# A change to a kernel

A Trainium2 kernel in Tile. Each change is traced through the code before it is run; then its result is given, and at the end why.

## The inputs

From the reference program:

~~~python
D_MODEL = 1024
BATCH = 1
SEQ = 256
DEPTH = 1
ML_HEADS = 4
ML_DQK = 128
ML_DV = 256
CONV_K = 4
RET_HEADS = 4
RET_DQK = 128
RET_DV = 256
ROPE_BASE = 10000.0
CHUNK = 128
N_EXPERTS = 32
TOP_K = 4
D_EXPERT = D_MODEL
SWIGLU_LIMIT = 7.0
SWIGLU_ALPHA = 1.702
EXPERT_BLOCK = 256
EPS = 1e-5
ML_QK_W = ML_HEADS * ML_DQK
ML_V_W = ML_HEADS * ML_DV
RET_QK_W = RET_HEADS * RET_DQK
RET_V_W = RET_HEADS * RET_DV
IN_SIZES = (2 * ML_QK_W, ML_V_W, ML_V_W, 2 * ML_HEADS, RET_QK_W, RET_QK_W, RET_V_W, RET_V_W, D_MODEL, D_MODEL)
D_IN = sum(IN_SIZES)
kernel_name = "hybrid_mlstm_retention_moe_adaln"
_drawn_inputs = setup_inputs
def setup_inputs(seed: int = 0) -> dict:
    key = jax.random.key(seed)
    ks = jax.random.split(key, 24)
    D, L, E, F = D_MODEL, DEPTH, N_EXPERTS, D_EXPERT
    nrm = lambda k, shape, s: jax.random.normal(k, shape, jnp.float32) * s
    x = nrm(ks[0], (BATCH, SEQ, D), 1.0)
    c = nrm(ks[1], (BATCH, D), 1.0)
    offsets = jax.random.randint(ks[2], (BATCH, 1), 0, 1024, dtype=jnp.int32)
    positions = offsets + jnp.arange(SEQ, dtype=jnp.int32)[None, :]
    b_i = -1.0 + nrm(ks[8], (L, ML_HEADS), 0.1)
    b_f = jnp.linspace(3.0, 6.0, ML_HEADS, dtype=jnp.float32)[None, :] + nrm(ks[9], (L, ML_HEADS), 0.1)
    return {
        "x": x,
        "c": c,
        "positions": positions,
        "w_ada": nrm(ks[3], (L, D, 6 * D), 0.5 * D ** -0.5),
        "b_ada": nrm(ks[4], (L, 6 * D), 0.02),
        "norm_mix_g": 1.0 + nrm(ks[5], (L, D), 0.02),
        "w_in": nrm(ks[6], (L, D, D_IN), D ** -0.5),
        "conv_w": nrm(ks[7], (L, CONV_K, 2 * ML_QK_W), CONV_K ** -0.5),
        "conv_b": nrm(ks[10], (L, 2 * ML_QK_W), 0.02),
        "b_if": jnp.concatenate([b_i, b_f], axis=-1),
        "ml_norm_g": 1.0 + nrm(ks[11], (L, ML_V_W), 0.02),
        "ret_norm_g": 1.0 + nrm(ks[12], (L, RET_V_W), 0.02),
        "w_branch_ml": nrm(ks[13], (L, ML_V_W, D), ML_V_W ** -0.5),
        "w_branch_ret": nrm(ks[14], (L, RET_V_W, D), RET_V_W ** -0.5),
        "w_out": nrm(ks[15], (L, D, D), D ** -0.5),
        "norm_ffn_g": 1.0 + nrm(ks[16], (L, D), 0.02),
        "w_router": nrm(ks[17], (L, D, E), D ** -0.5),
        "b_router": nrm(ks[18], (L, E), 0.01),
        "w_gate_up": nrm(ks[19], (L, E, D, 2 * F), D ** -0.5),
        "b_gate_up": nrm(ks[20], (L, E, 2 * F), 0.02),
        "w_down": nrm(ks[21], (L, E, F, D), F ** -0.5),
        "b_down": nrm(ks[22], (L, E, D), 0.02),
        "norm_final_g": 1.0 + nrm(ks[23], (D,), 0.02),
    }
def setup_inputs(seed=0):
    import zlib
    import numpy as np
    out = dict(_drawn_inputs(seed))
    spreads = {}
    factors = {'norm_mix_g': 7.214,
     'conv_b': 64.0,
     'ml_norm_g': 64.0,
     'ret_norm_g': 8.0,
     'norm_ffn_g': 13.699,
     'b_router': 28.898,
     'b_gate_up': 31.96,
     'b_down': 64.0,
     'norm_final_g': 8.572,
     'conv_w': 4.174}
    for name, (base, spread) in spreads.items():
        noise = np.random.default_rng([zlib.crc32(name.encode()), seed]).standard_normal(out[name].shape)
        drawn = base * np.exp(spread * noise) if base else spread * noise
        out[name] = __import__('jax').numpy.asarray(drawn.astype(out[name].dtype))
    for name, factor in factors.items():
        out[name] = (out[name] * factor).astype(out[name].dtype)
    return out
~~~

## The kernel

This version passes the check below. Parts that the changes do not touch are left out, as marked.

~~~python
import math
from contextlib import ExitStack
import numpy as np
import concourse.bass as bass
import concourse.tile as tile
from concourse import mybir
from concourse.bass import ds
from concourse._compat import with_exitstack
F32 = mybir.dt.float32
F32R = mybir.dt.float32r
BF16 = mybir.dt.bfloat16
I32 = mybir.dt.int32
U32 = mybir.dt.uint32
AF = mybir.ActivationFunctionType
OP = mybir.AluOpType
AX = mybir.AxisListType
PSUM = bass.MemoryType.PSUM
D = 1024
T = 256
# ... lines 20 to 22 left out
E = 32
K = 4
CAP = 64
EPS = 1e-5
QS = DK ** -0.5
BIG = 3.0e38
ALPHA = 1.702
LIMIT = 7.0
TAIL = ((0, 256), (256, 384), (384, 512))
def const_a(c):
    p = np.arange(128)
    ident = np.eye(128, dtype=np.float32)
# ... lines 35 to 41 stand in the diff
    rel = s[None, :] - s[:, None]
    causal = np.where(rel >= 0, 0.0, -1e30)
    decay = np.where(rel[:, None, :] >= 0, np.exp(lg[None, :, None] * np.maximum(rel, 0.0)[:, None, :]), 0.0) * QS
    kdec = np.exp(lg[None, :] * (127.0 - s)[:, None]) * QS
    qdec = np.broadcast_to(np.exp(lg[:, None] * (s + 1.0)[None, :])[None], (128, H, 128))
    inv = np.broadcast_to(10000.0 ** (-np.arange(64) / 64.0), (128, 64))
    parts = [causal, decay.reshape(128, -1), kdec, qdec.reshape(128, -1), inv]
    return np.ascontiguousarray(np.concatenate(parts, axis=1).astype(np.float32))
def rsqrt(nc, dst, v, t):
# ... lines 51 to 54 left out
    nc.vector.tensor_scalar(t, t, -0.5, 1.5, op0=OP.mult, op1=OP.add)
    nc.vector.tensor_mul(dst, dst, t)
class Weight:
    def __init__(self, tiles, dim=1):
        self.tiles, self.dim = tiles, dim
    def __getitem__(self, at):
        at = list(at) + [slice(None)] * (3 - len(at))
        i = at[self.dim]
        size = (8, 512)[self.dim - 1] // 2
        n, off = divmod(i if isinstance(i, int) else i.start, size)
        at[self.dim] = off if isinstance(i, int) else slice(off, off + i.stop - i.start)
        assert isinstance(i, int) or off + i.stop - i.start <= size
        return self.tiles[n][tuple(at)]
class Pieces:
    def __init__(self, tiles, cuts):
        self.tiles, self.cuts = tiles, cuts
    def __getitem__(self, at):
        _, k, cs = at
        n, off = divmod(8 * cs.start, 2048)
        width = cs.stop - cs.start
        assert (cs.start, cs.stop) in self.cuts and off + 8 * width <= 2048
        off += k * width
        return self.tiles[n].rearrange("p a b -> p (a b)")[:, off:off + width]
@with_exitstack
def block(ctx, tc, I, out, dbg=None):
    nc = tc.nc
    pe, dve, act, pool, sp = nc.tensor, nc.vector, nc.scalar, nc.gpsimd, nc.sync
    dbg = dbg or (lambda name, ap: None)
    cst = ctx.enter_context(tc.tile_pool(name="cst", bufs=1))
    big = ctx.enter_context(tc.tile_pool(name="big", bufs=1))
    def sb(pool_, shape, name, dt=F32, tag=None, bufs=None):
        return pool_.tile(shape, dt, name=name, tag=tag or name, bufs=bufs)
    def f32v(ap):
        return ap.bitcast(F32)
# ... lines 89 to 95 left out
    def place(tags, name, dim=1, pool_=big, cuts=((0, 512),)):
# ... lines 97 to 101 left out
        tiles = [region(tag, half, name + h, pool_=pool_) for tag, h in zip(tags, "ab")]
        return Weight(tiles, dim) if len(cuts) == 1 else Pieces(tiles, cuts)
    def oldest():
        return sorted(ready, key=lambda t: (ready[t], t))[:2]
    def flat(t):
        return t.rearrange("p a b -> p (a b)")
    def wslot(src, name, dim=1):
        w = place(oldest(), name, dim)
        for i, t in enumerate(w.tiles):
# ... lines 111 to 120 stand in the diff
    posm = sb(cst, [128, 2, E], "posm")
    lg = sb(cst, [128, 2, E + 4], "lg")
    pool.memset(lg, BIG)
    negm = sb(cst, [128, 2], "negm")
    mask = sb(cst, [128, 2, E], "mask", BF16)
    wm = sb(cst, [128, 2, E], "wm")
    wmT = sb(cst, [E, T], "wmT")
    rc = sb(cst, [128, 2], "rc")
    cols = sb(cst, [128, 128], "cols")
    nb = sb(cst, [1, E + 1], "nb", I32)
    fsc = sb(cst, [128, 8], "fsc")
    fsh = sb(cst, [128, 8], "fsh")
    gf = sb(cst, [128, D], "gf")
    ss = sb(cst, [128, 6, 2], "ss")
    blocks_of = lambda name: (lambda *i: (lambda h: I[name][(*i, h)]))
    ada, win = blocks_of("ada"), blocks_of("win")
    BADA, GMIX, GFFN, CW, CB, GML, GRET, GFIN = 0, 48, 56, 64, 96, 104, 112, 120
    def row_of(col8, dst, name, psum):
        for hf in range(2):
            p = psum(f"{name}{hf}")
            for q in range(4):
                k = hf * 4 + q
                pe.transpose(p[:, q * 128:(q + 1) * 128], col8[:, k:k + 1].to_broadcast([128, 128]), ident)
            act.activation(dst[:, hf * 512:(hf + 1) * 512], p, AF.Copy)
    ps = ctx.enter_context(tc.tile_pool(name="ps", bufs=2, space=PSUM))
    mm, tr, at = (lambda name, tag=tag, bufs=bufs: ps.tile([128, 512], F32, name=name, tag=tag, bufs=bufs)
                  for tag, bufs in (("mm", 4), ("tr", 2), ("at", 2)))
    def row_sum(row, z):
# ... lines 149 to 161 stand in the diff
        wt = mctx.enter_context(tc.tile_pool(name="wt", bufs=4))
        y = region("U6a", [128, 2, D], "y")
        U6b = region("U6b", [128, 2048], "U6b")
        ring = [0]
        def t2(name):
            ring[0] += 1
            i = ring[0] % 3 * 512
            return U6b[:, i:i + 512]
        wada = {}
        def load_ada(j, tag, q):
            if j not in wada:
                wada[j] = place(["U2a", "U1b"] if j == 1 else [tag + "a", tag + "b"], f"wada{j}", 2)
            for i in range(2):
                cs = slice(i * 1024, (i + 1) * 1024)
                sp.dma_start(flat(wada[j].tiles[q])[:, cs], ada(j)(q)[:, cs])
        wfirst = [place([f"W{z}a", f"W{z}b"], f"wfirst{z}") for z in range(3)]
        def load_first(z, s):
            h, cs = s // 2, slice(s % 2 * 1024, (s % 2 + 1) * 1024)
            sp.dma_start(flat(wfirst[z].tiles[h])[:, cs], win(z)(h)[:, cs])
        sp.dma_start(ca, I["const_a"])
# ... lines 182 to 185 left out
        sp.dma_start(rv, I["rows"])
        for t in range(2):
            sp.dma_start(x[:, t], I["x"][0, t * 128:(t + 1) * 128])
# ... lines 189 to 201 left out
        for i, z in enumerate((3, 0, 1, 2)):
# ... lines 203 to 207 left out
        def ada_cols(j, part, rhs, c0=0, n=4):
            p2 = tr(f"adac{j}{c0}")
            for q in range(n):
                pe.matmul(p2[:, q:q + 1], part[:, q * 128:(q + 1) * 128], rhs, start=True, stop=True)
            i = 4 * j + c0
            dve.tensor_add(mod[:, i:i + n], p2[:, :n], cols[:, BADA + i:BADA + i + n])
        def ada_mm(j, tag, q):
            p = tr(f"ada{j}{q}")
# ... lines 216 to 220 left out
            part = t2(f"part{j}{q}")
            dve.tensor_copy(part[:, :128], p[:, :128])
            act.activation(part[:, 128:256], p[:, 128:256], AF.Copy)
            return lambda: ada_cols(j, part, quad, 2 * q, 2)
        def row_seed(dst, off):
            pool.memset(dst, 0.0)
            sp.dma_start(dst[0:1], I["b_ada"][:, off:off + D])
        def ada_dve(js):
            for j in js:
                w = wslot(ada(j), f"wada{j}")
                row = {4: gm, 5: gm, 10: gf, 11: gf}.get(j)
                if row is not None:
                    part = row[:, (j % 2) * 512:(j % 2 + 1) * 512]
                else:
                    part = U6b[:, 1536:2048]
                for k in range(8):
                    if k or row is not None:
                        dve.scalar_tensor_tensor(part, w[:, k], csil[:, k:k + 1], part, op0=OP.mult, op1=OP.add)
# ... lines 239 to 276 left out
        def products1(o, k, part, a, i=0):
# ... lines 278 to 283 left out
        def products(o, w, name, a, row=None, cs=slice(0, 512)):
            n = cs.stop - cs.start
            per = 512 // n
            for q in range(0, 8, per):
# ... lines 288 to 290 left out
                part = split(wq, f"{name}q{q}")
# ... lines 292 to 298 left out
        def productsT(o, k, part):
            wh, wl = part
            for b in range(4):
                dst = o[b // 2][:, (b % 2) * 256:(b % 2 + 1) * 256]
                cs = slice(b * 128, (b + 1) * 128)
# ... lines 304 to 318 left out
        def modulated(k):
            hf = hfs[k % 3]
# ... lines 321 to 342 left out
        held = {}
# ... lines 344 to 358 left out
        def conv(z):
            cv = {}
            def taps(b):
                o = oqk[z]
                src = o[b // 2][:, (b % 2) * 256:(b % 2 + 1) * 256]
                return z * 4 + b, src, lambda j: cols[:, CW + j * 8 + z * 4 + b:CW + j * 8 + z * 4 + b + 1]
            for b in range(6):
                if b < 4:
                    c8, src, tap = taps(b)
# ... lines 368 to 371 left out
                if 0 < b < 5:
                    c8, src, tap = taps(b - 1)
# ... lines 374 to 377 left out
        def gate_weights():
            step = lambda part, q: wifs[:, part, q * 32:q * 32 + 288].rearrange("p (k c) -> p k c", c=36)[:, :, 0:4]
# ... lines 380 to 413 left out
        def gates():
# ... lines 415 to 435 left out
            for c in range(2):
                cs = slice(c * 128, (c + 1) * 128)
# ... lines 438 to 459 left out
        def weights_of_scores():
# ... lines 461 to 483 left out
            for c in range(2):
                cs = slice(c * 128, (c + 1) * 128)
# ... lines 486 to 526 left out
        def projections():
            names = ("v1", "rqk0", "rqk1", "rv0")
            parts = {}
# ... lines 530 to 543 left out
        with tc.manual_schedule(engines=engines):
# ... lines 545 to 593 left out
            for s in range(4):
# ... lines 595 to 609 left out
                else:
                    p2.append(split(wv0[:, ks[1]:ks[1] + 1], f"v0q{ks[1]}"))
# ... lines 612 to 621 left out
        with tc.manual_schedule(engines={pe.engine}):
            held["wv1"] = wslot(win(3), "v1")
            sp.dma_start(cb, I["const_b"])
            for z in range(2):
                held[f"wrqk{z}"] = wslot(win(6 + z), f"rqk{z}")
            held["wrv0"] = wslot(win(8), "rv0")
# ... lines 628 to 645 left out
        gm = sb(m, [128, D], "gm")
        row_seed(gm, 2 * D)
        def layernorm(src, name, den):
            st = sb(m, [128, 8, 6], f"st{name}", tag="st")
            mv = sb(m, [128, 8, 2], f"mv{name}", tag="mv")
            for c in range(2):
                for h in range(H):
                    dve.bn_stats(st[:, c * 4 + h], src[:, c, h, :DV])
                    dve.bn_aggr(mv[:, c * 4 + h], st[:, c * 4 + h])
            sc = sb(m, [128, 8], f"sc{name}", tag="lnsc")
            if den is not None:
# ... lines 657 to 659 left out
                dve.tensor_scalar(sc, r2, EPS, None, op0=OP.add)
            else:
                dve.tensor_scalar(sc, mv[:, :, 1], EPS, None, op0=OP.add)
# ... lines 663 to 667 left out
            for c in range(2):
                for h in range(H):
                    i = c * 4 + h
                    dve.tensor_scalar(src[:, c, h, :DV], src[:, c, h, :DV], mv[:, i, 0:1], sc[:, i:i + 1],
# ... lines 672 to 676 left out
        dv = nS[:, :, :, DV]
        dve.tensor_scalar(den, dv, -1.0, None, op0=OP.mult)
        dve.tensor_tensor(den, den, dv, op=OP.max)
        dve.tensor_tensor(den, den, gc[:, :, 64:68], op=OP.max)
        den = den.rearrange("p c h -> p (c h)")
        dve.reciprocal(den, den)
        layernorm(nS, "m", den)
        brow = sb(m2, [128, E], "brow")
# ... lines 685 to 691 stand in the diff
                act.activation(rvv[:, t, z * 512:(z + 1) * 512], o[t], AF.Copy)
            some(5)
        rqT, rkT = (U3a[:, z * 1024:(z + 1) * 1024].rearrange("p (t h j) -> p t h j", t=2, h=H) for z in range(2))
        rqd, rkd = qi, kw
        for t in range(2):
            for z, dst in ((0, rqT), (1, rkT)):
                p = tr(f"rT{z}{t}")
                for h in range(H):
                    pe.transpose(p[:, h * 128:(h + 1) * 128], rqk[z][:, t, h], ident)
                act.activation(dst[:, t].rearrange("p h j -> p (h j)"), p, AF.Copy)
        dve.tensor_mul(rqd.rearrange("p h j -> p (h j)"), rqT[:, 1].rearrange("p h j -> p (h j)"), qdec)
        dve.tensor_tensor(rkd, rk[:, 0], kdec.rearrange("p (h o) -> p h o", o=1).to_broadcast([128, H, 128]), op=OP.mult)
        for c in range(2):
            p = at(f"RS{c}")
# ... lines 706 to 709 left out
        for hp in range(2):
            p = at(f"Rs{hp}")
# ... lines 712 to 714 left out
            act.activation(Rs[:, 2 * hp:2 * hp + 2].rearrange("p h d -> p (h d)"), p, AF.Copy)
        rS = U4a[:, 0:2048].rearrange("p (c h d) -> p c h d", c=2, h=H)
        for c in range(2):
            for hp in range(2):
                p = at(f"rnum{c}{hp}")
# ... lines 720 to 725 left out
                act.activation(rS[:, c, 2 * hp:2 * hp + 2].rearrange("p h d -> p (h d)"), p, AF.Copy)
# ... lines 727 to 729 left out
        def gated(src, off, func, name):
            for z in range(2):
                o = proj1(win(off + z), f"{name}{z}", hh)
                for t in range(2):
                    s = t2(f"sg{name}{z}{t}")
                    act.activation(s, o[t], func)
                    for q in range(2):
                        d = src[:, t, 2 * z + q, :DV]
                        dve.tensor_mul(d, d, s[:, q * DV:(q + 1) * DV])
                some(6)
        def transposed(yHL, src, gcol, name, ks=range(4)):
            yH, yL = yHL
            for k2 in ks:
                p = tr(f"yT{name}{k2}")
                for q in range(2):
                    for t in range(2):
                        pe.transpose(p[:, q * 256 + t * 128:q * 256 + (t + 1) * 128], src(t, k2 * 2 + q), ident)
                if gcol is None:
                    pv = p.rearrange("p (q j) -> p q j", q=2)
                    act.activation(yH[:, 2 * k2:2 * k2 + 2], pv, AF.Copy)
                    dve.tensor_sub(yL[:, 2 * k2:2 * k2 + 2], pv, f32v(yH[:, 2 * k2:2 * k2 + 2]))
                else:
                    for q in range(2):
                        k = k2 * 2 + q
                        pq = p[:, q * 256:(q + 1) * 256]
                        g = cols[:, gcol + k:gcol + k + 1]
                        act.activation(yH[:, k], pq, AF.Copy, scale=g)
# ... lines 757 to 765 left out
        yy = [region("U3" + h, [128, 8, T], "ym" + h, F32R) for h in "ab"]
# ... lines 767 to 784 left out
        for z in range(2):
            row_sum(gm, z)
        dve.scalar_tensor_tensor(fsc, mod[:, 32:40], 1.0, cols[:, GFFN:GFFN + 8], op0=OP.add, op1=OP.mult)
        dve.tensor_copy(fsh, mod[:, 24:32])
        bp = at("rbias")
        for k in range(8):
            pe.matmul(bp[:, :E], fsh[:, k:k + 1].to_broadcast([128, 128]), wr[:, k], start=k == 0, stop=k == 7)
        dve.tensor_add(brow, bp[:, :E], brow)
        wrs = wr
        dve.tensor_tensor(wrs, wr, fsc.rearrange("p (k o) -> p k o", o=1).to_broadcast([128, 8, E]), op=OP.mult)
        yy = [region("U3" + h, [128, 8, T], "yr" + h, F32R) for h in "ab"]
        transposed(yy, heads(rS), GRET, "r")
        free("U4a")
        oo = [region("U5" + h, [128, 8, T], "o" + h, F32R) for h in "ab"]
        wb = blocks_of("bret")
        for z in range(2):
            zs = slice(z * 512, (z + 1) * 512)
            o = proj1(wb(z), f"bret{z}", yy)
            for t in range(2):
                tmp = t2(f"br{z}{t}")
                dve.tensor_mul(tmp, o[t], gr[:, t, zs])
                dve.tensor_add(y[:, t, zs], y[:, t, zs], tmp)
            transposed(oo, lambda t, k: y[:, t, k * 128:(k + 1) * 128], None, "o", range(2 * z, 2 * z + 2))
        dbg("y", y)
        free("U3a", "U3b", "U4b", "U6a", "U6b")
# ... lines 810 to 817 stand in the diff
            for c0, c1 in ((0, 256), (256, 512)) if z else ((0, 512),):
                n = c1 - c0
                cs = slice(z * 512 + c0, z * 512 + c1)
                o = [mm(f"wout{z}_{c0}p{t}")[:, :n] for t in range(2)]
                products(o, w, f"wout{z}_{c0}", oo, row=gm[:, cs], cs=slice(c0, c1))
                k0, nk = (z * 512 + c0) // 128, n // 128
                if part == 2:
                    loads.enter_context(tc.manual_schedule(engines={sp.engine}))
                    chain.enter_context(tc.manual_schedule(engines={pe.engine}))
                for t in range(2):
                    dve.tensor_add(x[:, t, cs], x[:, t, cs], o[t])
                for t in range(2):
                    dve.scalar_tensor_tensor(o[t], x[:, t, cs], 1.0, x[:, t, cs], op0=OP.mult, op1=OP.mult,
                                             accum_out=ss[:, part, t:t + 1])
                for i in range(0, 2 * nk, 4):
                    tk = [(j // nk, k0 + j % nk) for j in range(i, i + 4)]
                    p = tr(f"x1T{part}{i}")
                    for j, (t, k) in enumerate(tk):
# ... lines 836 to 843 stand in the diff
                if part == 1:
# ... lines 845 to 851 stand in the diff
        dve.tensor_scalar(ss[:, 2], ss[:, 2], 1.0 / D, EPS, op0=OP.mult, op1=OP.add)
        rsqrt(nc, rc, ss[:, 2], ss[:, 3])
        for t in range(2):
            dve.scalar_tensor_tensor(lg[:, t, :E], lp[:, t * E:(t + 1) * E], rc[:, t:t + 1], brow, op0=OP.mult, op1=OP.add)
        dbg("lg", lg[:, :, :E])
        mx = sb(m2, [128, 2, 8], "mx")
        m4 = sb(m2, [128, 2, 8], "m4")
        pool.memset(m4, BIG)
        lr = sb(m2, [128, 2, E + 4], "lr")
# ... lines 861 to 866 left out
        pp = at("pos")
# ... lines 868 to 870 left out
        row_sum(gf, 0)
        dve.scalar_tensor_tensor(posm, pp[:, :2 * E].rearrange("p (t e) -> p t e", t=2), 1.0, mask, op0=OP.add, op1=OP.mult)
# ... lines 873 to 875 left out
    s = ctx.enter_context(tc.tile_pool(name="moe", bufs=2, reuse_waits="tile"))
    zctx = ExitStack()
    z = zctx.enter_context(tc.tile_pool(name="z", bufs=1, reuse_waits="tile"))
    yacc = None
    def weights():
        ws = sb(s, [128, 2], "ws", bufs=1)
        for t in range(2):
            act.activation(wm[:, t], lg[:, t, :E], AF.Exp, bias=negm[:, t:t + 1])
        dve.tensor_mul(wm, wm, mask)
        dve.tensor_reduce(ws, wm, axis=AX.X, op=OP.add)
        dve.reciprocal(ws, ws)
        dve.tensor_tensor(wm, wm, ws.rearrange("p (t o) -> p t o", o=1).to_broadcast([128, 2, E]), op=OP.mult)
        dbg("wm", wm)
    def blocks():
        p = at("cnt")
        pe.matmul(p[:, :E], tri[:, 1], mask[:, 0], start=True, stop=False)
        pe.matmul(p[:, :E], tri[:, 1], mask[:, 1], start=False, stop=True)
        nbf = sb(s, [1, 2, E], "nbf", bufs=1)
        dve.tensor_scalar(nbf[:, 0], p[0:1, :E], float(CAP), None, op0=OP.is_gt)
        for b in range(2, T // CAP):
            dve.tensor_scalar(nbf[:, 1], p[0:1, :E], float(b * CAP), None, op0=OP.is_gt)
            dve.tensor_add(nbf[:, 0], nbf[:, 0], nbf[:, 1])
        dve.tensor_copy(nb[:, :E], nbf[:, 0])
        dve.tensor_reduce(nbf[:, 1, 0:1], nbf[:, 0], axis=AX.X, op=OP.add)
        dve.tensor_copy(nb[:, E:E + 1], nbf[:, 1, 0:1])
        p = at("wmT")
        for t in range(2):
            pe.transpose(p[:E, t * 128:(t + 1) * 128], wm[:, t], ident)
        dve.tensor_copy(wmT, p[:E, :T])
    def gather(pair):
        oh = s.tile([128, 2, 2, CAP], F32, name=f"oh{pair}", tag="oh")
        for t in range(2):
            for q in range(2):
                e = 2 * pair + q
                dve.tensor_scalar(oh[:, t, q], iota, posm[:, t, e:e + 1], rc[:, t:t + 1], op0=OP.is_equal, op1=OP.mult)
        xg = s.tile([128, 8, 128], F32, name=f"xg{pair}", tag="xg")
        def step(hf):
            p = tr(f"xgp{pair}{hf}")
            for q in range(2):
                k = hf * 2 + q
                for t in range(2):
                    pe.matmul(p[:, q * 128:(q + 1) * 128], x[:, t, k * 128:(k + 1) * 128],
                              oh[:, t].rearrange("p q s -> p (q s)"), start=t == 0, stop=t == 1)
            for q in range(2):
                k = hf * 2 + q
                pq = p[:, q * 128:(q + 1) * 128]
                if q:
                    dve.tensor_scalar(xg[:, k], pq, fsc[:, k:k + 1], fsh[:, k:k + 1], op0=OP.mult, op1=OP.add)
                else:
                    act.activation(xg[:, k], pq, AF.Identity, bias=fsh[:, k:k + 1], scale=fsc[:, k:k + 1])
        return xg, step
    def combiner(pair):
        ow = tmp.tile([128, 2, 2, CAP], F32, name=f"ow{pair}", tag="ow", bufs=1)
        for t in range(2):
# ... lines 930 to 941 stand in the diff
        sg = tmp.tile([128, 256], F32, name=f"sg{name}", tag="sws")
        dve.tensor_scalar(g[:r], v[:, 0], LIMIT, None, op0=OP.min)
        act.activation(sg[:r], g[:r], AF.Sigmoid, scale=ALPHA)
        dve.tensor_scalar(a[:r], v[:, 1], LIMIT, -LIMIT, op0=OP.min, op1=OP.max)
        dve.scalar_tensor_tensor(a[:r], a[:r], 1.0, g[:r], op0=OP.add, op1=OP.mult)
        dve.tensor_mul(a[:r], a[:r], sg[:r])
    o, todo = [], []
    def finish(base, c0, c1, src):
        if c0 == 0:
            o[:] = [s.tile([128, D], F32, name=f"o{t}", tag="xg") for t in range(2)]
        cs = slice(c0, c1)
        i = FIN.index(c0)
        for t in range(2):
            dve.tensor_add(x2[:, t, cs], base[:, t, cs], src[t])
        for t in range(2):
            dve.scalar_tensor_tensor(o[t][:, cs], x2[:, t, cs], 1.0, x2[:, t, cs], op0=OP.mult, op1=OP.mult,
                                     accum_out=ss[:, i, t:t + 1])
        if c1 < D:
            for t in range(2):
                dve.tensor_mul(o[t][:, cs], x2[:, t, cs], gn[:, cs])
# ... lines 962 to 967 left out
        dve.tensor_scalar(ss[:, 2], ss[:, 2], 1.0 / D, EPS, op0=OP.mult, op1=OP.add)
        rsqrt(nc, ss[:, 5], ss[:, 2], ss[:, 4])
        for t in range(2):
            r = ss[:, 5, t:t + 1]
            act.activation(o[t][:, :512], o[t][:, :512], AF.Copy, scale=r)
            dve.tensor_scalar(o[t][:, 512:c0], o[t][:, 512:c0], r, None, op0=OP.mult)
            dve.scalar_tensor_tensor(o[t][:, c0:], x2[:, t, c0:], r, gn[:, c0:], op0=OP.mult, op1=OP.mult)
            for n in range(2):
                ns = slice(n * 512, (n + 1) * 512)
                sp.dma_start(out[0, t * 128:(t + 1) * 128, ns], o[t][:, ns])
    FIN = (0, 512, 768, 896)
    NP = E // 2
    def gu(pair, n, q):
        return wslot(w1(2 * pair + q, n), f"gu{pair}{n}{q}")
    def dn(pair, n, q):
        return wslot(w2(2 * pair + q, n), f"dn{pair}{n}{q}")
    early = {(0, n, q): gu(0, n, q) for n, q in ((1, 0), (1, 1), (0, 1), (2, 0), (2, 1), (3, 0), (3, 1))}
    early[0, 0, 0] = place(["Za", "Zb"], "gu000", pool_=z)
# ... lines 986 to 1044 stand in the diff
                cuts = ((0, 512),)
# ... lines 1046 to 1057 stand in the diff
                for k in range(8):
# ... lines 1059 to 1077 stand in the diff
            x2 = region(tags[0], [128, 2, D], "x2")
# ... lines 1079 to 1088 stand in the diff
        zero = s.tile([128, 128], F32, name="zero", tag="oh")
# ... lines 1090 to 1103 stand in the diff
                oh = s.tile([128, 2, CAP], F32, name="ohx", tag="oh")
                ow = tmp.tile([128, 2, CAP], F32, name="owx", tag="ow", bufs=1)
# ... lines 1106 to 1112 stand in the diff
                act.activation(cwT, p[:CAP, :T], AF.Copy)
                xg = s.tile([128, 8, CAP], F32, name="xgx", tag="xg")
                p = tr("xgpx")
                for k in range(8):
                    for t in range(2):
                        pe.matmul(p[:, k * CAP:(k + 1) * CAP], x[:, t, k * 128:(k + 1) * 128], oh[:, t],
                                  start=t == 0, stop=t == 1)
                for k in range(8):
                    act.activation(xg[:, k], p[:, k * CAP:(k + 1) * CAP], AF.Identity,
                                   bias=fsh[:, k:k + 1], scale=fsc[:, k:k + 1])
                aT = tmp.tile([128, 8, CAP], F32, name="aTx", tag="aT", bufs=1)
# ... lines 1124 to 1130 stand in the diff
                    swiglu(p, a, f"x{n}", CAP)
                    p = tr(f"aTpx{n}")
# ... lines 1133 to 1148 stand in the diff
            finish(x2, c0, c1, [yacc[t][c0 // 512][:, a:a + c1 - c0] for t in range(2)])
_INS = ["x", "positions", "b_ada", "b_if", "b_router", "b_down"]
_ROWS = ["b_ada", "norm_mix_g", "norm_ffn_g", "conv_w", "conv_b", "ml_norm_g", "ret_norm_g", "norm_final_g"]
def halves(w, dim=1, rows="kp"):
    *lead, _, cols = w.shape
    w = w.reshape(*lead, *((8, 128) if rows == "kp" else (128, 8)), cols // 512, 512)
    n = len(lead)
    k, p, b, c = (n, n + 1, n + 2, n + 3) if rows == "kp" else (n + 1, n, n + 2, n + 3)
    w = w.transpose(*range(n), b, p, k, c)
    if dim == 1:
        w = w.reshape(*lead, cols // 512, 128, 2, 2048).swapaxes(-2, -3)
    else:
        w = w.reshape(*lead, cols // 512, 128, 8, 2, 256).transpose(*range(n + 1), n + 3, n + 1, n + 2, n + 4)
    return np.ascontiguousarray(w.reshape(*lead, cols // 512, 2, 128, 2048))
def apart(a):
    return a.reshape(*a.shape[:-1], -1, 256, 2).swapaxes(-1, -2).reshape(a.shape)
def arranged(inputs):
    I = {n: np.asarray(a) for n, a in inputs.items()}
    arrays = {n: np.ascontiguousarray(I[n]) for n in _INS}
    arrays["const_a"] = const_a(I["c"])
    arrays["const_b"] = const_b()
    arrays["rows"] = np.concatenate([I[n].reshape(-1, 128) for n in _ROWS])
    win = I["w_in"][0]
    arrays["win"] = halves(np.concatenate([win[:, :3072], win[:, 3080:]], axis=1))
    by_rows = lambda w: np.ascontiguousarray(w.reshape(8, 128, -1).swapaxes(0, 1).reshape(128, -1))
    arrays["wif"] = by_rows(win[:, 3072:3080])
    arrays["wr"] = by_rows(I["w_router"][0])
    ada = I["w_ada"][0]
    arrays["ada"] = np.concatenate([halves(ada[:, :2048], 2, "pk"), halves(ada[:, 2048:], 1, "pk")])
    for n, name in (("bml", "w_branch_ml"), ("bret", "w_branch_ret")):
        arrays[n] = halves(I[name][0])
    wout = I["w_out"][0]
    arrays["wout"] = np.concatenate([halves(wout[:, :512]), halves(wout[:, 512:], 2)])
    arrays["bgu"] = np.ascontiguousarray(apart(I["b_gate_up"][0]).reshape(E, 4, 512).swapaxes(0, 1).reshape(128, 512))
    arrays["w1"] = halves(apart(I["w_gate_up"][0]))
    w2 = I["w_down"][0]
    arrays["w2"] = halves(w2)
    last = w2[E - 2:, :, 512:].reshape(2, 8, 128, 512).swapaxes(1, 2)
    tail = [last[:, :, :, c0:c1].reshape(2, 128, -1) for c0, c1 in TAIL]
    tail = np.concatenate(tail, axis=2).reshape(2, 128, 2, 2048).swapaxes(1, 2)
    arrays["tail"] = np.ascontiguousarray(tail)
    return arrays
# ... lines 1191 to 1197 stand in the diff
    for n, a in arrays.items():
        feed[f"in_{n}"] = a
        I[n] = nc.dram_tensor(f"in_{n}", a.shape, mybir.dt.from_np(a.dtype), kind="ExternalInput").ap()
    o = nc.dram_tensor("out_0", (1, T, D), F32, kind="ExternalOutput").ap()
    with tile.TileContext(nc) as tc:
        block(tc, I, o)
    r = run_bass_kernel_spmd(nc, [feed], core_ids=[0])
    return r.results[0]["out_0"]
~~~

## The check

Each version is built for the chip and then run in the instruction-level simulator with its race detector on. The run must end, and the outputs must be finite and agree with the reference within bounds. A version can fail by a data race, a semaphore race, a deadlock, NaN or inf, wrong values, a read of memory that it has not written, or a refusal by the build. The simulator fills memory that was never written with NaN and refuses most reads of bytes that still belong to an earlier tile. Tile gives a tile its slot at its first write; tiles of one tag take their slots in the order in which the code first writes them, while other ready work may be reordered; a deadlock over slots is found when the kernel is built. The race detector takes semaphore waits and drains, with what follows from them, as order. Queue order serves between TensorE's matmuls and transposes, except in the row-tile case below; on another engine it does not order a compute instruction's write after an earlier compute instruction's read, whatever the distance. It also counts as data races, when nothing orders them, two engines on one PSUM bank and 32-partition quadrant, reads included; two matmuls from different row tiles of one tiling mode into one bank and quadrant; and two Pool instructions in which different Q7 cores both read or both write the same 16 partitions, the cores being counted from each operand's start partition. A wait on an engine's compute instruction covers its earlier compute instructions. Most reads of SBUF or PSUM bytes last written under another tensor's name are refused, padding included.

## Change 1, to the kernel above

~~~diff
--- before.py
+++ after.py
@@ -35,7 +35,8 @@
     iota = np.broadcast_to(np.arange(1, 65, dtype=np.float32), (128, 64))
     before = (p[:, None] < p[None, :]).astype(np.float32)
     quad = ((p % 32) == 0).astype(np.float32)[:, None]
-    return np.ascontiguousarray(np.concatenate([ident, iota, before, quad, c[0].reshape(128, 8)], axis=1))
+    thirds = ((p[:, None] % 32 == np.arange(32)[None]) & (p[:, None] < 96)).astype(np.float32)
+    return np.ascontiguousarray(np.concatenate([ident, iota, before, quad, c[0].reshape(128, 8), thirds], axis=1))
 def const_b():
     s = np.arange(128, dtype=np.float64)
     lg = np.log((1.0 - 2.0 ** (-5.0 - np.arange(H, dtype=np.float32))).astype(np.float64))
@@ -111,10 +112,11 @@
             sp.dma_start(flat(t), src(i))
         return w
     LO, HI = slice(0, 4), slice(4, 8)
-    ca = sb(cst, [128, 329], "ca")
+    ca = sb(cst, [128, 361], "ca")
     ident, iota, quad = ca[:, 0:128], ca[:, 128:192], ca[:, 320:321]
     x = sb(cst, [128, 2, D], "x")
-    bgu = sb(cst, [128, 512], "bgu")
+    bgu = sb(cst, [96, 4, 512], "bgu", BF16)
+    id3 = sb(cst, [96, E], "id3", BF16)
     ones = sb(cst, [128, 128], "ones")
     dve.memset(ones, 1.0)
     tri = sb(cst, [128, 2, 128], "tri", BF16)
@@ -149,13 +151,8 @@
         p = tr(f"rs{z}")
         pe.matmul(p, ones, row[:, z * 512:(z + 1) * 512], start=True, stop=True)
         act.activation(row[:, z * 512:(z + 1) * 512], p, AF.Copy)
-    def selector(pair):
-        sel = cst.tile([128, 4, 2, CAP], F32, name=f"sel{pair}", tag="sel")
-        dve.tensor_copy(sel, ident.rearrange("p (n e o) -> p n e o", n=4, o=1)[:, :, 2 * pair:2 * pair + 2].to_broadcast([128, 4, 2, CAP]))
-        return sel
-    def bias(p, sel, n):
-        pe.matmul(p, sel[:, n].rearrange("p q s -> p (q s)"), bgu, start=True, stop=False, skip_group_check=True)
-        return p
+    def bias(p, e, n, rows=slice(0, CAP)):
+        pe.matmul(p[rows], id3[:, e:e + 1].to_broadcast([96, CAP]), bgu[:, n], start=True, stop=False, skip_group_check=True)
     with ExitStack() as mctx:
         m2 = mctx.enter_context(tc.tile_pool(name="rout", bufs=1))
         m = mctx.enter_context(tc.tile_pool(name="mix", bufs=1))
@@ -685,7 +682,16 @@
         sp.dma_start(brow, bass.AP(tensor=I["b_router"].tensor, offset=I["b_router"].offset, ap=[[0, 128], [1, E]]))
         wr = sb(m2, [128, 8, E], "wr")
         sp.dma_start(flat(wr), I["wr"])
-        sp.dma_start(bgu, I["bgu"])
+        bf = sb(m2, [128, 512], "bf")
+        bp3 = sb(m2, [128, 3, 512], "bp3", BF16)
+        sp.dma_start(bf, I["bgu"])
+        for i in range(3):
+            act.activation(bp3[:, i], bf, AF.Copy)
+            if i < 2:
+                dve.tensor_sub(bf, bf, bp3[:, i])
+            for n in range(4):
+                sp.dma_start(bgu[i * 32:(i + 1) * 32, n], bp3[n * 32:(n + 1) * 32, i])
+        dve.tensor_copy(id3, ca[:96, 329:361])
         for z in range(2):
             o = proj1(win(8 + z), f"rv{z}", hh) if z else held["rv0"]
             for t in range(2):
@@ -810,8 +816,6 @@
         wb = blocks_of("wout")
         lp = at("logits")
         loads, chain = ExitStack(), ExitStack()
-        pending = {}
-        sel = selector(0)
         part = 0
         for z in range(2):
             w = wslot(wb(z), f"wout{z}", dim=1 + z)
@@ -836,8 +840,6 @@
                         pe.transpose(p[:, j * 128:(j + 1) * 128], x[:, t, k * 128:(k + 1) * 128], ident)
                     xt = sb(m2, [128, 4, 128], f"xt{part}{i}", tag="x1T", bufs=2)
                     act.activation(xt.rearrange("p k j -> p (k j)"), p, AF.Copy)
-                    if part == 2:
-                        pending[0, 0] = bias(mm("gup00"), sel, 0)
                     for j, (t, k) in enumerate(tk):
                         pe.matmul(lp[:, t * E:(t + 1) * E], xt[:, j], wrs[:, k],
                                   start=k == 0 and t == 0, stop=k == 7, skip_group_check=True)
@@ -845,7 +847,6 @@
                     act.activation(warm, ss[:, 0, 0:1], AF.Sqrt)
                     dve.tensor_add(ss[:, 0], ss[:, 0], ss[:, 1])
                 part += 1
-        pending[0, 1] = bias(mm("gup01"), sel, 1)
         dbg("x1", x)
         free("U5a", "U5b")
         dve.tensor_add(ss[:, 2], ss[:, 0], ss[:, 2])
@@ -930,12 +931,15 @@
             for q in range(2):
                 e = 2 * pair + q
                 dve.tensor_scalar(ow[:, t, q], iota, posm[:, t, e:e + 1], wm[:, t, e:e + 1], op0=OP.is_equal, op1=OP.mult)
-        cwT = tmp.tile([128, T], F32, name=f"cwT{pair}", tag="cwT", bufs=1)
-        p = tr(f"cwp{pair}")
-        for t in range(2):
-            pe.transpose(p[:, t * 128:(t + 1) * 128], ow[:, t].rearrange("p q s -> p (q s)"), ident)
-        act.activation(cwT, p[:, :T], AF.Copy)
-        return cwT
+        ohT = tmp.tile([128, T], F32R, name=f"ohT{pair}", tag="ohT", bufs=1)
+        wsl = tmp.tile([128, 1], F32, name=f"wsl{pair}", tag="wsl", bufs=2)
+        def turn():
+            p = tr(f"cwp{pair}")
+            for t in range(2):
+                pe.transpose(p[:, t * 128:(t + 1) * 128], ow[:, t].rearrange("p q s -> p (q s)"), ident)
+            dve.tensor_scalar(ohT, p[:, :T], 0.0, None, op0=OP.is_gt)
+            dve.tensor_reduce(wsl, p[:, :T], axis=AX.X, op=OP.add)
+        return ohT, wsl, turn
     def swiglu(p, a, name, r=128):
         v = p[:r].rearrange("p (z f) -> p z f", z=2)
         g = tmp.tile([128, 256], F32, name=f"g{name}", tag="swg")
@@ -986,59 +990,69 @@
     first = {(0, 0, 0): dn(0, 0, 0), (0, 0, 1): dn(0, 0, 1)}
     for i, tz in enumerate(early[0, 0, 0].tiles):
         sp.dma_start(flat(tz), w1(0, 0)(i))
+    yacc = [[mm(f"ya{t}{n}") for n in range(2)] for t in range(2)]
+    waiting = []
+    def fill():
+        while waiting:
+            waiting.pop(0)()
+    xg, step = gather(0)
+    for hf in range(2):
+        step(hf)
+    weights()
     for pair in range(NP):
         last = pair == NP - 1
-        if pair:
-            sel = selector(pair)
-        xg, step = gather(pair)
-        for hf in range(2 if pair == 0 else 4):
-            step(hf)
-        if pair == 0:
-            weights()
         def activated(n, p):
             a = tmp.tile([128, 256], F32, name=f"a{pair}{n}", tag="swa")
             swiglu(p, a, f"{pair}{n}")
-            p = tr(f"aTp{pair}{n}")
-            for q in range(2):
-                pe.transpose(p[:, q * 128:(q + 1) * 128], a[:, q * 128:(q + 1) * 128], ident)
-            act.activation(aT[:, 2 * n:2 * n + 2].rearrange("p k s -> p (k s)"), p[:, :256], AF.Copy)
+            def turn(aT):
+                p = tr(f"aTp{pair}{n}")
+                for q in range(2):
+                    pe.transpose(p[:, q * 128:(q + 1) * 128], a[:, q * 128:(q + 1) * 128], ident)
+                act.activation(aT[:, 2 * n:2 * n + 2].rearrange("p k s -> p (k s)"), p[:, :256], AF.Copy)
+            waiting.append(lambda: turn(aT))
         order = (0, 1, 2, 3) if pair else (1, 0, 2, 3)
-        before = []
+        held = []
         for i, n in enumerate(order):
             w = [early.pop((pair, n, q), None) or gu(pair, n, q) for q in range(2)]
-            p = pending.pop((pair, n), None) or bias(at(f"gup{pair}{n}"), sel, n)
+            p = at(f"gup{pair}{n}")
+            for q in range(2):
+                bias(p, 2 * pair + q, n, slice(q * CAP, (q + 1) * CAP))
             for k in range(8):
                 for q in range(2):
                     pe.matmul(p[q * CAP:(q + 1) * CAP], xg[:, k, q * CAP:(q + 1) * CAP], w[q][:, k],
                               start=False, stop=k == 7, skip_group_check=True)
                 if pair == i == 0 and k in (1, 3):
                     step(2 + k // 2)
-            if pair == 0 and n == 3:
-                chain.close()
-            if pair == n == 0:
+                if k == 4:
+                    fill()
+                    if pair == 0 and i == 2:
+                        row_sum(gf, 1)
+            if pair == 0 and i == 1:
                 zctx.close()
                 tmp = ctx.enter_context(tc.tile_pool(name="tmp", bufs=2, reuse_waits="tile"))
             if i == (pair == 0):
                 aT = tmp.tile([128, 8, 128], F32, name=f"aT{pair}", tag="aT", bufs=1)
-            if i > (pair == 0):
-                while before:
-                    activated(*before.pop(0))
-            before.append((n, p))
-        activated(*before.pop())
-        if pair == 0:
-            row_sum(gf, 1)
-            yacc = [[mm(f"ya{t}{n}") for n in range(2)] for t in range(2)]
+                ohT, wsl, turn = combiner(pair)
+                waiting.append(turn)
+                if last:
+                    for t in range(2):
+                        dve.tensor_add(x2[:, t, 512:], x[:, t, 512:], yacc[t][1])
+            held.append((n, p))
+            if i >= (pair == 0):
+                while held:
+                    activated(*held.pop(0))
         if pair == 1:
             blocks()
-            bdk = tmp.tile([E, D], F32, name="bdk", tag="yp", bufs=1)
-            sp.dma_start(bdk, I["b_down"][0])
-            dve.tensor_mul(bdk, bdk, gf[:E])
-            for t in range(2):
-                for n in range(2):
-                    pe.matmul(yacc[t][n], wmT[:, t * 128:(t + 1) * 128], bdk[:, n * 512:(n + 1) * 512], start=False,
-                              stop=False, skip_group_check=True)
-        cwT = combiner(pair)
-        yp = tmp.tile([128, D], F32, name=f"yp{pair}", tag="yp", bufs=1)
+            for n in range(2):
+                bdk = tmp.tile([E, 512], F32, name=f"bdk{n}", tag=("yp", "yph")[n], bufs=1)
+                sp.dma_start(bdk, I["b_down"][0, :, n * 512:(n + 1) * 512])
+                dve.tensor_mul(bdk, bdk, gf[:E, n * 512:(n + 1) * 512])
+                def down_biases(n, bdk):
+                    for t in range(2):
+                        pe.matmul(yacc[t][n], wmT[:, t * 128:(t + 1) * 128], bdk, start=False, stop=False, skip_group_check=True)
+                waiting.append(lambda n=n, bdk=bdk: down_biases(n, bdk))
+        if not last:
+            xg, step = gather(pair + 1)
         for n in range(2):
             if not last:
                 w = [first.pop((pair, n, q), None) or dn(pair, n, q) for q in range(2)]
@@ -1046,12 +1060,12 @@
             else:
                 cuts = TAIL if n else ((0, 512),)
                 w = [place(oldest(), f"dn{pair}{n}{q}", cuts=cuts) for q in range(2)]
-                step = 512 if n else 1024
-                for i in range(0, 4096, step):
+                size = 512 if n else 1024
+                for i in range(0, 4096, size):
                     for q in range(2):
                         h, c = divmod(i, 2048)
                         src = I["tail"][q, h] if n else w2(2 * pair + q, n)(h)
-                        sp.dma_start(flat(w[q].tiles[h])[:, c:c + step], src[:, c:c + step])
+                        sp.dma_start(flat(w[q].tiles[h])[:, c:c + size], src[:, c:c + size])
             for c0, c1 in cuts:
                 p = at(f"dnp{pair}{n}{c0}")
                 cs = slice(n * 512 + c0, n * 512 + c1)
@@ -1059,19 +1073,31 @@
                     for q in range(2):
                         pe.matmul(p[q * CAP:(q + 1) * CAP, :c1 - c0], aT[:, k, q * CAP:(q + 1) * CAP], w[q][:, k, c0:c1],
                                   start=k == 0, stop=k == 7, skip_group_check=True)
-                dve.tensor_mul(yp[:, cs], p[:, :c1 - c0], gf[:, cs])
+                    if k == 3:
+                        fill()
+                    if n and k > 3 and not last:
+                        step(k - 4)
+                yp = tmp.tile([128, 512], F32, name=f"yp{pair}{n}{c0}", tag="yp", bufs=1)[:, :c1 - c0]
+                dve.scalar_tensor_tensor(yp, p[:, :c1 - c0], wsl, gf[:, cs], op0=OP.mult, op1=OP.mult)
                 if todo:
                     finish(*todo.pop())
                 if last and n:
                     y2 = tr(f"y2{c0}").rearrange("p (t c) -> p t c", t=2)
                     for t in range(2):
-                        pe.matmul(y2[:, t, :c1 - c0], cwT[:, t * 128:(t + 1) * 128], yp[:, cs], start=True, stop=True)
+                        pe.matmul(y2[:, t, :c1 - c0], f32v(ohT[:, t * 128:(t + 1) * 128]), yp, start=True, stop=True)
                     todo.append((x2, 512 + c0, 512 + c1, [y2[:, t, :c1 - c0] for t in range(2)]))
                     continue
-                for t in range(2):
-                    pe.matmul(yacc[t][n], cwT[:, t * 128:(t + 1) * 128], yp[:, cs], start=pair == 0, stop=pair >= NP - 2,
-                              skip_group_check=True)
+                parts = [tmp.tile([128, 512], F32R, name=f"yp{h}{pair}{n}", tag=f"yp{h}", bufs=1) for h in "hl"]
+                act.activation(parts[0], yp, AF.Copy)
+                dve.tensor_sub(parts[1], yp, f32v(parts[0]))
+                def combine(pair, n, ohT, parts):
+                    for t in range(2):
+                        for i, part in enumerate(parts):
+                            pe.matmul(yacc[t][n], ohT[:, t * 128:(t + 1) * 128], part, start=pair == i == 0,
+                                      stop=i == 1 and pair >= NP - 2, skip_group_check=True)
+                waiting.append(lambda pair=pair, n=n, ohT=ohT, parts=parts: combine(pair, n, ohT, parts))
                 if last:
+                    fill()
                     todo.append((x, 0, 512, [yacc[t][0] for t in range(2)]))
         if pair == NP - 2:
             tags = oldest()
@@ -1079,10 +1105,9 @@
             gn = region(tags[1], [128, D], "gn")
             for tag in tags:
                 del ready[tag]
-            row_of(cols[:, GFIN:GFIN + 8], gn, "gn", tr)
-            for t in range(2):
-                dve.tensor_add(x2[:, t, 512:], x[:, t, 512:], yacc[t][1])
+            waiting.append(lambda: row_of(cols[:, GFIN:GFIN + 8], gn, "gn", tr))
     finish(*todo.pop())
+    chain.close()
     loads.close()
     more = nc.values_load(nb[0:1, E:E + 1], min_val=0, max_val=T * K // CAP)
     with tc.If(more > 0):
@@ -1090,14 +1115,14 @@
         dve.memset(zero, 0.0)
         for t in range(2):
             for n in range(2):
-                pe.matmul(yacc[t][n], zero, bgu, start=True, stop=True)
+                pe.matmul(yacc[t][n], zero, gf[:, :512], start=True, stop=True)
         with tc.For_i(0, E, 1) as e:
             pcur = s.tile([128, 2], F32, name="pcur", tag="pcur", bufs=1)
             wcur = s.tile([128, 2], F32, name="wcur", tag="wcur", bufs=1)
-            sel = cst.tile([128, 4, CAP], F32, name="selx", tag="sel")
+            sel = s.tile([96, CAP], BF16, name="selx", tag="selx", bufs=1)
             dve.tensor_copy(pcur, posm[:, :, ds(e, 1)].rearrange("p t o -> p (t o)"))
             dve.tensor_copy(wcur, wm[:, :, ds(e, 1)].rearrange("p t o -> p (t o)"))
-            dve.tensor_copy(sel, ident.rearrange("p (n e) -> p n e", n=4)[:, :, ds(e, 1)].to_broadcast([128, 4, CAP]))
+            dve.tensor_copy(sel, id3[:, ds(e, 1)].to_broadcast([96, CAP]))
             n_e = nc.values_load(nb[0:1, ds(e, 1)], min_val=0, max_val=T // CAP - 1)
             with tc.For_i(0, n_e, 1) as b:
                 dve.tensor_scalar(pcur, pcur, float(-CAP), None, op0=OP.add)
@@ -1106,7 +1131,7 @@
                 for t in range(2):
                     dve.tensor_scalar(oh[:, t], iota, pcur[:, t:t + 1], rc[:, t:t + 1], op0=OP.is_equal, op1=OP.mult)
                     dve.tensor_scalar(ow[:, t], iota, pcur[:, t:t + 1], wcur[:, t:t + 1], op0=OP.is_equal, op1=OP.mult)
-                cwT = tmp.tile([CAP, T], F32, name="cwTx", tag="cwT", bufs=1)
+                cwT = tmp.tile([CAP, T], F32, name="cwTx", tag="swa")
                 p = tr("cwpx")
                 for t in range(2):
                     pe.transpose(p[:CAP, t * 128:(t + 1) * 128], ow[:, t], ident)
@@ -1124,7 +1149,7 @@
                 for n in range(4):
                     w = wslot(lambda h: I["w1"][ds(e, 1), n, h].rearrange("o p c -> (o p) c"), f"gux{n}")
                     p = at(f"gupx{n}")
-                    pe.matmul(p[:CAP], sel[:, n], bgu, start=True, stop=False)
+                    pe.matmul(p[:CAP], sel, bgu[:, n], start=True, stop=False)
                     for k in range(8):
                         pe.matmul(p[:CAP], xg[:, k], w[:, k], start=False, stop=k == 7)
                     a = tmp.tile([128, 256], F32, name=f"ax{n}", tag="swa")
@@ -1133,16 +1158,16 @@
                     for q in range(2):
                         pe.transpose(p[:, q * CAP:(q + 1) * CAP], a[:CAP, q * 128:(q + 1) * 128], ident[:CAP, :CAP])
                     act.activation(aT[:, 2 * n:2 * n + 2].rearrange("p k s -> p (k s)"), p[:, :2 * CAP], AF.Copy)
-                yp = tmp.tile([CAP, D], F32, name="ypx", tag="yp", bufs=1)
                 for n in range(2):
                     ns = slice(n * 512, (n + 1) * 512)
                     w = wslot(lambda h: I["w2"][ds(e, 1), n, h].rearrange("o p c -> (o p) c"), f"dnx{n}")
                     p = at(f"dnpx{n}")
                     for k in range(8):
                         pe.matmul(p[:CAP], aT[:, k], w[:, k], start=k == 0, stop=k == 7)
-                    dve.tensor_mul(yp[:, ns], p[:CAP], gf[:CAP, ns])
+                    yp = tmp.tile([CAP, 512], F32, name=f"ypx{n}", tag="yp", bufs=1)
+                    dve.tensor_mul(yp, p[:CAP], gf[:CAP, ns])
                     for t in range(2):
-                        pe.matmul(yacc[t][n], cwT[:, t * 128:(t + 1) * 128], yp[:, ns], start=False, stop=True,
+                        pe.matmul(yacc[t][n], cwT[:, t * 128:(t + 1) * 128], yp, start=False, stop=True,
                                   skip_group_check=True)
         for c0, c1 in zip(FIN, FIN[1:] + (D,)):
             a = c0 % 512
@@ -1191,7 +1216,7 @@
 def kernel(**inputs):
     import concourse.bacc as bacc
     from concourse.bass_utils import run_bass_kernel_spmd
-    nc = bacc.Bacc("TRN2", target_bir_lowering=False, num_devices=1)
+    nc = bacc.Bacc("TRN2", target_bir_lowering=False, num_devices=1, dynamic_dma_scratch_size=1024)
     arrays = arranged(inputs)
     I = {}
     feed = {}
~~~

### Trace

1. The hunks, in order.
- `const_a` appends `thirds`, [128,32].
- `ca` widens to 361; `bgu` becomes [96,4,512] BF16; `id3` [96,32] BF16 is new.
- `selector` goes; `bias` becomes one K=96 matmul per expert.
- `bf` and `bp3` are new in pool `rout`, with three splitting trips and twelve SBUF-to-SBUF DMAs.
- `pending`, which used two `mm` banks, goes.
- `combiner` returns `ohT`, `wsl`, `turn` in place of `cwT`.
- The pair loop gains `waiting`/`fill`, early `yacc`, a `gather` one pair ahead and `bdk` in halves.
- The down loop uses `yp` per half and F32R parts `yph`, `ypl`.
- `chain.close()` moves to after the last pair.
- The overflow loop uses `selx`, `cwTx` under `swa`, and half-width `ypx`.
- `dynamic_dma_scratch_size=1024` is passed.

2. Constants. 128+64+128+1+8 = 329, so `thirds` occupies 329..360 and `ca[:96, 329:361]` reads exactly it. The existing DMA of `I["const_a"]` fills all 361 columns. For p<96, `id3[p, e]` is 1 where p%32 == e.

3. Does `bgu` hold the right rows? The host row is n*32+e. `bgu[i*32:(i+1)*32, n]` takes `bp3[n*32:(n+1)*32, i]`, so row i*32+e of `bgu[:, n]` is part i of expert e. i=0: Activation rounds `bf` to bf16, DVE subtracts. i=1: the same. i=2: rounds only. Three 8-bit parts cover fp32's 24 bits, and multiplying by 1 is exact. The twelve DMAs cover i in 0..2 and n in 0..3, all 96 rows; source and destination are both BF16, so no cast is needed on SP. Partitions come from dim 0 on both sides. Every byte is written under its own name before a matmul reads it.

4. `bias` in PSUM. For q=0 the output is partitions 0..63, for q=1 64..127, both `start=True`. The Trainium skill's PSUM page says the clear covers the bank times the written quadrants, so q=1 clears quadrants 2 and 3 only and q=0's bias survives. The later `start=False` matmuls add. The K=96 and K=128 operands all start at partition 0, so no second row tile position enters. Both operands are bf16, and the sums are fp32.

5. Bank counts. `mm` has four slots and `yacc` needs four; the wout outputs have their last readers before the first `combine`. For `at`, pair 0 holds n=1 and n=0 together (two slots), then `activated` emits their only readers before n=2 is written. Pair 1 and later holds one. `cnt` and `wmT` come after n=3's swiglu. Two banks suffice.

6. Is `waiting` able to block in-order PE? Pair 0: i=0 and i=1 find it empty. After i=1 it holds the combiner's turn, turn for n=1, turn for n=0. i=2 at k=4 empties it, and `row_sum(gf, 1)` follows. i=3 empties n=2's turn; the down pass at n=0, k=3 empties n=3's. Down k=0..3 reads `aT` slices of n=0,1; k=6,7 follow n=3's turn. Middle pair: i=0, k=4 runs the prior pair's second `combine`; `combiner(pair)` is called after that loop, so the new `ohT` is written after the old one's last PE read. The late-bound `aT` is replaced only when no old turn is left. At most two `swa` tiles wait, against two slots.

7. `yph` and `ypl`, one slot each. Half 0's combine is emitted at n=1, k=3, before half 1's parts are written. Half 1's is emitted in the next pair's i=0. `bdk` half 1 borrows `yph` after that point in pair 1; its reader `down_biases` runs at n=0, k=3, before pair 1's own `yp`/`yph` writes. Each first write has its predecessor's last reader earlier in the code, so PE and SP in code order meet no cycle here.

8. `yacc` start bits. `start=pair == i == 0` is true for part h of pair 0 on each bank; part l accumulates. `down_biases` follows both halves' starts, since half 1 starts in pair 1's i=0. No bank accumulates on stale bits.

9. Values. Each slot has at most one token, so after the transpose each partition of `p` has at most one nonzero. `wsl`, the sum over 256 columns, is that weight; `is_gt 0` gives the one-hot. A weight that underflowed to zero would contribute zero either way. `yp` carries wsl·p·gf, split into a rounded F32R high part and its remainder, then multiplied by 1. DVE takes one PSUM input in each of these operations. The last half uses `f32v(ohT)` with fp32 `yp`, matching dtypes.

10. Gather ahead. `step(k - 4)` for k=4..7 fills `xg[:, 0..7]` of the next pair before its i=0. `xg` alternates two slots, and the older one was last read a pair before. In pair 0, steps 0 and 1 come before the loop; k=1 and k=3 supply slices 4..7 before use. Renaming the DMA width to `size` keeps it from overwriting `step`.

11. Last pair. At i=0, k=4 the queue runs combine(NP-2, 1) and `row_of` for `gn`; then `x2[:, t, 512:]` reads a complete `yacc[t][1]`. Half 0 is combined by the explicit `fill()` before `finish` reads `yacc[t][0]`. `y2` tiles are consumed one cut behind, within two `tr` slots.

12. Overflow loop. `cwTx` now shares `swa` (two slots) with `ax0..ax3`, yet is read after them. Does `ax1` wait on `cwTx` for ever? That would need strict rotation. Tile allocates from a free pool: `cwTx` keeps one slot and `ax0` releases the other after its transposes, so `ax1`, `ax2`, `ax3` reuse it in turn. `zero` times finite `gf` gives zeros with `start=True`. `selx` [96,64] is written before the inner loop reads it.

13. Space. `tmp` was 1024+1024+6144+4096+4096 = 16384; it is now 1024+1024+64+6144+4096+6144 = 18496, with `wsl` counted as two 32-byte slots. `cst` gains 128+2048+64 and loses `sel`'s 2048, net 192. `rout` gains 2048+3072 = 5120. The scratch size argument is evidently meant to cover this; by the Trainium skill's SBUF page the default carveout is 16 KiB per partition. The full total cannot be formed, since region sizes are left out. The DMAs shown are issued from SP, which does not use that ring.

14. Weighing. Nothing traced fails. The riskiest access is the `swa` slot of `ax1` while `cwTx` lives, closed by free-pool allocation; next comes the unformed space total. The forecast is that the version passes, with deadlock or lack of space as the residual risks.

Verdict before the run: it passes the check (chance of passing: 77 in 100).

### Result

The version passed the check. It also gave the right result on a Trainium2 chip.

## Why change 1 passed

A near version deadlocked:

~~~text
DeadlockException: Deadlock detected!
Tile oh4_4270 (needed by I-4271, InstTensorScalarPtr from kernel.py::911) is waiting for a slot of tag 'oh' of pool 'moe' (bufs=2); all of that tag's slots are held by oh2_3720, oh3_3997.
Tile bdk1_3717 (needed by I-3718, InstDMACopy from kernel.py::1048) is waiting for a slot of tag 'yp' of pool 'tmp' (bufs=1); all of that tag's slots are held by bdk0_3714.
Tile ow3_4133 (needed by I-4134, InstTensorScalarPtr from kernel.py::933) is waiting for a slot of tag 'ow' of pool 'tmp' (bufs=1); all of that tag's slots are held by ow2_3860.
If the tiles on a line above must be live at the same time, raise bufs= for their tag or give some of them another tag.
[cut]
~~~

From that version to this one:

~~~diff
--- before.py
+++ after.py
@@ -1045,5 +1045,5 @@
             blocks()
             for n in range(2):
-                bdk = tmp.tile([E, 512], F32, name=f"bdk{n}", tag="yp", bufs=1)
+                bdk = tmp.tile([E, 512], F32, name=f"bdk{n}", tag=("yp", "yph")[n], bufs=1)
                 sp.dma_start(bdk, I["b_down"][0, :, n * 512:(n + 1) * 512])
                 dve.tensor_mul(bdk, bdk, gf[:E, n * 512:(n + 1) * 512])
~~~

The place where the near version broke was `bdk`. In pair 1 both halves are loaded and scaled in the code before any matmul reads them: `down_biases` is only queued in `waiting`, and `fill()` runs it in the down pass at `n = 0`, `k == 3`, after matmuls k=0..3.

With both halves under `"yp"` and `bufs=1`, the message shows bdk1 (I-3718, InstDMACopy) waiting for the slot that bdk0 holds. bdk0 is freed by its matmuls. Those stand behind matmuls reading `dn(1, 0, q)`, whose SP loads come in the code after bdk1's DMA. SP and PE are inside `manual_schedule` until `chain.close()` and `loads.close()`. Taking that as code order, SP waits for PE and PE for SP. The weight link is likely: the message names only the slot. The waits of oh4 and ow3 fit a PE stopped in pair 1.

`tag=("yp", "yph")[n]` gives bdk1 a slot whose previous tile, pair 0's second `yph`, was last read by the `combine` that pair 1's first `fill()` ran at `i = 0`, `k == 4`. Pair 1's own `yp` and `yph` are written after `down_biases`.

The deciding rule, from the message and code order: a one-slot tile's last reader must not stand behind work that needs loads queued behind the next tile's blocked load.

The trace in hindsight. Step 7 decided it: "Each first write has its predecessor's last reader earlier in the code" is the property the near version lacks, and it places bdk's reader at `n = 0`, `k == 3`. Step 6 supports it with the `fill()` order. It left unsaid that the pair 1 down weights load behind bdk1.

The recounts hold: 16384 and 18496 bytes for `tmp`, 192 for `cst`, 5120 for `rout`.

Step 13's total rested on left-out region sizes; the build that passed settles it, as it settles step 12's `swa` reuse, which rested on a free-pool reading. The chip's right result was a separate run.

To carry over. When reads are deferred into a queue, check for each one-slot tag that the earlier tile's queued reader does not follow work whose loads are issued, on an engine kept in code order, after the DMA that waits for that slot.
